# A change to a kernel

A Trainium2 kernel in Tile for eight cores. Each change is traced through the code before it is run; then its result is given, and at the end why.

## The inputs

From the reference program:

~~~python
D_MODEL = 2048
BATCH = 1
SEQ = 512
DEPTH = 1
PLE_DIM = 256
SG_HEADS = 4
SG_HEAD_DIM = 128
SG_WIDTH = SG_HEADS * SG_HEAD_DIM
SG_CHUNK = 128
SC_GROUPS = 4
SC_GROUP_DIM = 128
SC_WIDTH = SC_GROUPS * SC_GROUP_DIM
SC_KERNEL = 3
GDN_HEADS = 8
GDN_HEAD_DIM = 128
GDN_WIDTH = GDN_HEADS * GDN_HEAD_DIM
GDN_CONV = 4
GDN_CHUNK = 64
MIX_WIDTH = SG_WIDTH + SC_WIDTH + GDN_WIDTH
D_FF = 4 * D_MODEL
EPS = 1e-6
IN_SIZES = (2 * SG_WIDTH, 3 * SC_WIDTH, 3 * GDN_WIDTH, GDN_WIDTH, GDN_HEADS, GDN_HEADS)
IN_COLS = int(sum(IN_SIZES))
IN_SPLITS = [int(s) for s in np.cumsum(IN_SIZES)[:-1]]
kernel_name = "hybrid_sgu_shortconv_gdn_block"
_first_inputs = setup_float32
_narrow_inputs = setup_float32
~~~

The reference program's inputs, by name, type and shape, before any split over the cores:

~~~text
x: bfloat16 [1, 512, 2048]
p: bfloat16 [1, 1, 512, 256]
norm_mix: bfloat16 [1, 2048]
w_in: bfloat16 [1, 2048, 6672]
sg_ln_g: bfloat16 [1, 512]
sg_ln_b: bfloat16 [1, 512]
sg_w: bfloat16 [1, 4, 128, 128]
sg_b: bfloat16 [1, 4, 128]
sc_conv: bfloat16 [1, 3, 512]
gdn_conv: bfloat16 [1, 4, 3072]
gdn_a_log: bfloat16 [1, 8]
gdn_dt_bias: bfloat16 [1, 8]
gdn_norm: bfloat16 [1, 128]
out_norm_a: bfloat16 [1, 512]
out_norm_b: bfloat16 [1, 512]
w_o: bfloat16 [1, 2048, 2048]
norm_ffn: bfloat16 [1, 2048]
w_ff1: bfloat16 [1, 2048, 8192]
w_ff2: bfloat16 [1, 8192, 2048]
norm_ple: bfloat16 [1, 2048]
w_ple_gate: bfloat16 [1, 2048, 2048]
w_ple_proj: bfloat16 [1, 256, 2048]
norm_final: bfloat16 [2048]
~~~

## The kernel

This version passes the check below. Parts that the changes do not touch are left out, as marked.

~~~python
import math
from collections import deque
import numpy as np
import ml_dtypes
from concourse import mybir, bass
BF = mybir.dt.bfloat16
F32 = mybir.dt.float32
OP = mybir.AluOpType
AF = mybir.ActivationFunctionType
G8 = [list(range(8))]
ALL = ("core_a", "core_b", "hbm")
PAIR = ("core_a", "core_b")
EPS = 1e-6
def input_shard_spec():
    return {
        "p": (None, None, ALL, None),
        "sg_ln_g": (None, PAIR),
        "sg_ln_b": (None, PAIR),
        "sg_w": (None, PAIR, None, None),
        "sg_b": (None, PAIR, None),
        "sc_conv": (None, None, PAIR),
        "gdn_a_log": (None, ALL),
        "gdn_dt_bias": (None, ALL),
        "out_norm_a": (None, PAIR),
        "out_norm_b": (None, PAIR),
        "w_o": (None, None, ALL),
        "norm_ffn": (None, ALL),
        "w_ff1": (None, None, ALL),
        "w_ff2": (None, ALL, None),
    }
R_SC, R_GN, R_OA, R_OB, R_SB, R_NF, R_PLE, R_B = 0, 3, 4, 5, 6, 7, 9, 25
def constants():
    i = np.arange(128)
    I, J = i[:, None], i[None, :]
    c = {}
    c["ident"] = (I == J).astype(np.float32)
    c["ident2"] = c["ident"]
    for s in range(7):
        c["m%d" % s] = ((I >> (s + 1) == J >> (s + 1)) & ((I >> s) & 1 == 1) & ((J >> s) & 1 == 0)).astype(np.float32)
    c["tril"] = (J <= I).astype(np.float32)
    c["triu"] = (I <= J).astype(np.float32)
    c["pair"] = (I % 64 == J % 64).astype(np.float32)
    c["up"] = np.where(J > I, 1e30, 0).astype(np.float32)
    names = list(c)
    return names, np.stack([c[n] for n in names], 1).astype(ml_dtypes.bfloat16)
def kernel(tc, ins, outs):
    nc = tc.nc
    out = outs[0]
    PE, DV, AC, PO, SP = nc.tensor, nc.vector, nc.scalar, nc.gpsimd, nc.sync
    pid = SP.partition_id()
    pidv = DV.partition_id()
    pidp = PO.partition_id()
    pida = AC.partition_id()
    with tc.sbuf_pool(name="big", bufs=1) as big, tc.sbuf_pool(name="sb", bufs=1) as sb, tc.psum_pool(name="ps", bufs=1) as pp:
        BANKS = {"A": (0, 2), "B": (2, 4), "C": (6, 2)}
        def bank(name, tag, dt=F32):
            first, n = BANKS[tag]
            return pp.tile([128, 512 if dt == F32 else 1024], dt, name=name, tag=tag, bufs=n, offset=first * 2048)
        def one_bank(name, i):
            return pp.tile([128, 512], F32, name=name, offset=i * 2048)
        def st(shape, dt, name, **kw):
            return sb.tile(shape, dt, name=name, **kw)
        def at(off, shape, name, dt=BF, **kw):
            return big.tile(shape, dt, name=name, offset=off, **kw)
        def after(waiter, earlier):
            tc.add_manual_dep(waiter.ins, earlier.ins.name, mybir.DependencyInfo(mybir.DependencyClass.Sync, mybir.DependencyReason.DATA), reason="paced load")
        onesb = st([128, 128], BF, "onesb")
        DV.memset(onesb[:], 1.0)
        onec = st([128, 1], F32, "onec")
        DV.memset(onec[:], 1.0)
# ... lines 71 to 78 left out
        dumb = bank("dumb", "A")
        def keep_busy(n):
            for _ in range(n):
                PE.matmul(dumb[:], lhsT=dum[:, 0:128], rhs=dum[:], start=True, stop=True)
        with tc.manual_schedule(engines={mybir.EngineType.PE, mybir.EngineType.Activation, mybir.EngineType.DVE, mybir.EngineType.Pool}):
# ... lines 84 to 95 left out
            C = {n: cbt[:, j - 2, :] for j, n in enumerate(cn) if j >= 2}
# ... lines 97 to 99 left out
            def wload(off, col, n, name, dyn):
                t = at(off, [128, 16, n], name)
                SP.dma_start(out=t[:], in_=wbig[:, :, bass.ds(col + dyn * n, n)])
                return t
            w_ab = st([128, 16, 16], BF, "w_ab")
            SP.dma_start(out=w_ab[:], in_=wbig[:, :, 6656:6672])
            wk = at(32896, [128, 16, 128], "wk")
            for hf in range(2):
                SP.dma_start(out=wk[:, hf * 8:hf * 8 + 8, :], in_=wbig[:, hf * 8:hf * 8 + 8, bass.ds(3584 + pid * 128, 128)])
            SP.dma_start(out=cbt[:], in_=cbd[:, 2:, :])
            SP.dma_start(out=prmG[:], in_=ins["gdn_conv"][0].rearrange("j (s h c) -> j s h c", s=3, h=8)[:, :, bass.ds(pid, 1), :].rearrange("j s o c -> j s (o c)"))
            wv = wload(32896 + 8192, 4608, 128, "wv", pid)
            wq = wload(32896 + 4096, 2560, 128, "wq", pid)
# ... lines 113 to 115 left out
            for j in range(2):
                SP.dma_start(out=wsg[:, :, j, :], in_=wbig[:, :, bass.ds(512 * j + hp * 128, 128)])
            wsc = at(65792, [128, 16, 3, 128], "wsc")
            for j in (1, 2, 0):
                SP.dma_start(out=wsc[:, :, j, :], in_=wbig[:, :, bass.ds(1024 + 512 * j + hp * 128, 128)])
            xown = st([128, 4, 256], BF, "xown")
            SP.dma_start(out=xown[:], in_=ins["x"][0].rearrange("(t p) c -> p t c", p=128)[:, :, bass.ds(pid * 256, 256)])
            wo = at(78080, [128, 16, 256], "wo")
            SP.dma_start(out=wo[:], in_=ins["w_o"][0].rearrange("(k p) c -> p k c", p=128))
            wf1 = [at(86272 + 8192 * i, [128, 16, 256], "wf1_%d" % i) for i in range(4)]
            def load_ff1(i):
                return SP.dma_start(out=wf1[i][:], in_=ins["w_ff1"][0].rearrange("(k p) c -> p k c", p=128)[:, :, i * 256:(i + 1) * 256])
            load_ff1(0)
            load_ff1(1)
            nfb = st([128, 2, 512], BF, "nfb")
            for hf in range(2):
                SP.dma_start(out=nfb[hf * 64:hf * 64 + 64, :, :], in_=ins["norm_final"][:].rearrange("(b h c) -> h b c", b=2, h=2)[hf].partition_broadcast(64))
            dtb = st([128, 2], BF, "dtb")
            PO.dma_start(out=dtb[:, 0:1], in_=ins["gdn_dt_bias"][:, :].partition_broadcast(128).rearrange("p a b -> p (a b)"))
            PO.dma_start(out=dtb[:, 1:2], in_=ins["gdn_a_log"][:, :].partition_broadcast(128).rearrange("p a b -> p (a b)"))
            prmB = st([R_B, 128], BF, "prmB")
            PO.dma_start(out=prmB[R_SC:R_SC + 3, :], in_=ins["sc_conv"][0])
            PO.dma_start(out=prmB[R_GN:R_GN + 1, :], in_=ins["gdn_norm"][:, :])
            PO.dma_start(out=prmB[R_OA:R_OA + 1, :], in_=ins["out_norm_a"][:, :])
            PO.dma_start(out=prmB[R_OB:R_OB + 1, :], in_=ins["out_norm_b"][:, :])
            PO.dma_start(out=prmB[R_SB:R_SB + 1, :], in_=ins["sg_b"][0])
            PO.dma_start(out=prmB[R_NF:R_NF + 2, :], in_=ins["norm_ffn"][0].rearrange("(r c) -> r c", c=128))
            PO.dma_start(out=prmB[R_PLE:R_PLE + 16, :], in_=ins["norm_ple"][0].rearrange("(r c) -> r c", c=128))
            ones32 = st([128, 128], F32, "ones32")
            DV.memset(ones32[:], 1.0)
# ... lines 146 to 149 left out
            eal = st([128, 1], F32, "eal")
            AC.activation(out=eal[:], in_=dtb[:, 1:2], func=AF.Exp)
            def rsq(o, i):
                PO.tensor_tensor(out=o, in0=i, in1=mhalf[:, 0:o.shape[-1]], op=OP.pow)
            def param_cols(prm, n, name, tag="A"):
                b = bank(name + "b", tag, BF)
                PE.transpose(b[:, 0:n], prm[:], ident[0:n, 0:n])
                t = st([128, n], F32, name)
                DV.tensor_copy(out=t[:], in_=b[:, 0:n])
                return t
            pcA = param_cols(prmA, 16, "pcA")
            sqx = at(139520, [128, 16, 512], "sqx")
# ... lines 162 to 164 left out
            for i in range(4):
                for j in range(4):
                    k = 4 * i + j
                    src = xT[i][:, j, :]
                    if j == 1 or j == 3:
                        AC.activation(out=sqx[:, k, :], in_=src, func=AF.Square)
                    else:
                        (DV if j == 0 else PO).tensor_tensor(out=sqx[:, k, :], in0=src, in1=src, op=OP.mult)
                    DV.tensor_scalar(out=xnT[:, k, 2:514], in0=src, scalar1=pcA[:, k:k + 1], scalar2=None, op0=OP.mult)
                for j in (0, 1, 3, 2):
                    for t in range(4):
                        PE.matmul(ssb[:, t:t + 1], lhsT=sqx[:, 4 * i + j, t * 128:(t + 1) * 128], rhs=onesb[:, 0:1], start=False, stop=(i == 3 and j == 2 and t == 3))
                keep_busy(4 if i < 3 else 1)
            ab = bank("ab", "C")
            def ab_mm(i):
                for k in range(16):
                    PE.matmul(ab[:, i * 16:i * 16 + 16], lhsT=xnT[:, k, 2 + i * 128:2 + i * 128 + 128], rhs=w_ab[:, k, :], start=(k == 0), stop=(k == 15))
            for i in range(4):
                ab_mm(i)
            sst = st([128, 4], F32, "sst")
            DV.tensor_scalar(out=sst[:], in0=ssb[:, 0:4], scalar1=1.0 / 2048, scalar2=EPS, op0=OP.mult, op1=OP.add)
            rx = st([128, 4], F32, "rx")
            rsq(rx[:], sst[:])
            sgw_raw = st([128, 128], BF, "sgw_raw")
            PO.dma_start(out=sgw_raw[:], in_=ins["sg_w"][0, 0])
            lnb = st([128, 2, 128], BF, "lnb")
            PO.dma_start(out=lnb[:, 0, :], in_=ins["sg_ln_g"][:, :].partition_broadcast(128).rearrange("p a b -> p (a b)"))
            PO.dma_start(out=lnb[:, 1, :], in_=ins["sg_ln_b"][:, :].partition_broadcast(128).rearrange("p a b -> p (a b)"))
            pt = st([64, 256], BF, "pt")
            PO.dma_start(out=pt[:], in_=ins["p"][0, 0])
            xh = at(57472, [128, 16, 258], "xh")
            tha = (pida % 2) * 256
            th_ = (pidp % 2) * 256
            def xh_copy(q):
                AC.copy(out=xh[:, q * 4:q * 4 + 4, :], in_=xnT[:, q * 4:q * 4 + 4, bass.ds(tha, 258)])
            xh_copy(0)
            xh_copy(1)
            def rows_diag(r, n):
                dd = at(147712, [128, 4, 128], "rsd", tag="rsd", bufs=2)
                for c in range(n):
                    DV.tensor_scalar(out=dd[:, c, :], in0=ident, scalar1=r[:, c:c + 1], scalar2=None, op0=OP.mult)
                return dd
            def rows_mm(dd, n, name, tag):
                w = bank(name + "rw", tag)
                for c in range(n):
                    PE.matmul(w[:, c * 128:(c + 1) * 128], lhsT=onesb[:], rhs=dd[:, c, :], start=True, stop=True)
                return w
            def sum_cols(sq, n, name, tag):
                b = bank(name + "ss", tag)
                for c in range(n):
                    PE.matmul(b[:, c:c + 1], lhsT=sq[:, c * 128:(c + 1) * 128], rhs=onesb[:, 0:1], start=True, stop=True)
                return b[:, 0:n]
            dgc = st([128, 15, 128], BF, "dgc")
            rdx = rows_diag(rx, 4)
# ... lines 219 to 244 left out
            def need(key):
                while key not in V:
                    fill(0.01 - owed[0])
            def later(cost, f):
                todo.append((cost, f))
            V = {}
            def mm_job(name, n_mm, cost, mm, tag="A"):
                def step(i):
                    def f():
                        if i == 0:
                            V[name] = bank(name, tag)
                        mm(V[name], i)
                    return f
                return [(cost, step(i)) for i in range(n_mm)]
            def proj_job(w, name):
                return mm_job(name, 16, 0.263, lambda b, k: PE.matmul(b[:], lhsT=w[:, k, :], rhs=xnT[:, k, 2:514], start=(k == 0), stop=(k == 15)))
            def silu2(y, name):
                th = at(143616, [128, 512], "th", tag="th", bufs=2)
                AC.activation(out=th[:], in_=y, func=AF.Tanh, scale=0.5)
                o = st([128, 512], BF, name)
                DV.scalar_tensor_tensor(out=o[:], in0=th[:], scalar=1.0, in1=y, op0=OP.add, op1=OP.mult)
                return o
            def pre_(name):
                pre = st([128, 515], BF, "pre", tag="pre", bufs=2)
                DV.memset(pre[:, 0:3], 0.0)
                DV.tensor_tensor(out=pre[:, 3:515], in0=V[name + "p"][:], in1=rrow[:, 2:514], op=OP.mult)
                V[name + "pre"] = pre
            def cv_(s, name):
                pre = V[name + "pre"]
                cv = bank(name + "cv", "A")
                for j in range(4):
                    PE.matmul(cv[:], lhsT=dgc[:, 4 * s + j, :], rhs=pre[:, j:j + 512], start=(j == 0), stop=(j == 3))
                V[name + "2"] = silu2(cv[:], name + "2")
            def sq_(name):
                sq = at(145664, [128, 512], "sq", tag="sq", bufs=2)
                AC.activation(out=sq[:], in_=V[name + "2"][:], func=AF.Square)
                V[name + "sq"] = sq
            def tok(src, name, tag):
                b = bank(name, tag, BF)
                for c in range(4):
                    PE.transpose(b[:, c * 128:(c + 1) * 128], src[:, c * 128:(c + 1) * 128], ident)
                return b[:, 0:512].rearrange("p (c d) -> p c d", c=4)
            def bc(col):
                return col.unsqueeze(2).broadcast_to([128, 4, 128])
            CH = [slice(c * 128, (c + 1) * 128) for c in range(4)]
# ... lines 290 to 299 left out
            def vt_():
                vt = tok(V["v2"], "vt", "C")
                DV.tensor_tensor(out=vk[:, :, 0:128], in0=vt, in1=bc(V["hbr"][:]), op=OP.mult)
                V["vt"] = vt
            def q_ss():
                b = sum_cols(V["qsq"][:], 4, "q", "C")
                bq = st([128, 4], F32, "bq")
                DV.tensor_scalar(out=bq[:], in0=b, scalar1=4 * EPS, scalar2=128 * EPS, op0=OP.add, op1=OP.mult)
                V["bq"] = bq
# ... lines 309 to 323 left out
            def uv_mm(b, i):
                n, k = i // 16, i % 16
                PE.matmul(b[:, n * 256:(n + 1) * 256], lhsT=xh[:, k, 2 + n * 128:2 + n * 128 + 128], rhs=wsg[:, k, :, :].rearrange("p a b -> p (a b)"), start=(k == 0), stop=(k == 15))
# ... lines 327 to 348 left out
                    PO.tensor_scalar(out=dgc[:, 12 + j, :], in0=ident, scalar1=V["pcB"][:, R_SC + j:R_SC + j + 1], scalar2=None, op0=OP.mult)
# ... lines 350 to 360 left out
                DV.tensor_scalar(out=zg[:], in0=z2[:], scalar1=V["pcB"][:, R_GN:R_GN + 1], scalar2=0.5, op0=OP.mult, op1=OP.mult)
# ... lines 362 to 392 left out
            def sc_mm(j):
                lo, n = (2, 256) if j == 0 else (0, 258)
                return mm_job("scp%d" % j, 16, 0.134, lambda b, k: PE.matmul(b[:, 0:n], lhsT=wsc[:, k, j, :], rhs=xh[:, k, lo:258], start=(k == 0), stop=(k == 15)))
# ... lines 396 to 410 left out
                    DV.scalar_tensor_tensor(out=ya[:], in0=fb[:, n * 128:(n + 1) * 128], scalar=V["pcB"][:, R_SB:R_SB + 1], in1=V["g2"][:, n, 0, :], op0=OP.add, op1=OP.mult)
# ... lines 412 to 425 left out
            def yat_():
                b = bank("yaT", "C")
                for n in range(2):
                    PE.matmul(b[:, n * 128:(n + 1) * 128], lhsT=V["ya"][n][:], rhs=V["da"][n][:], start=True, stop=True)
                AC.activation(out=ysg[:], in_=b[:, 0:256], func=AF.Copy, scale=V["pcB"][:, R_OA:R_OA + 1])
            def sc1_():
                gcs_ = st([128, 258], BF, "gcs")
                DV.tensor_tensor(out=gcs_[:], in0=V["scp1"][:, 0:258], in1=V["rh2"][:], op=OP.mult)
                V["gcs"] = gcs_
            def sc2_():
                gm = st([128, 258], BF, "gm")
                DV.tensor_tensor(out=gm[:], in0=V["scp2"][:, 0:258], in1=V["gcs"][:], op=OP.mult)
                V["gm"] = gm
# ... lines 439 to 458 left out
            def y_ss():
                b = sum_cols(V["ybq"][:], 2, "y", "C")
                v = st([128, 2], F32, "yv")
                DV.tensor_scalar(out=v[:], in0=b, scalar1=1.0 / 128, scalar2=EPS, op0=OP.mult, op1=OP.add)
                rsq(v[:], v[:])
                V["ydd"] = rows_diag(v, 2)
            def y_out():
                w = rows_mm(V["ydd"], 2, "y", "C")
                DV.scalar_tensor_tensor(out=ysc[:], in0=V["yb"][:], scalar=V["pcB"][:, R_OB:R_OB + 1], in1=w[:, 0:256], op0=OP.mult, op1=OP.mult)
# ... lines 468 to 526 left out
            UT = [None, None]
            def mask(e, s):
                e.tensor_tensor(out=nM[s][:], in0=negA[:], in1=C["m%d" % s].unsqueeze(1).broadcast_to([128, 4, 128]), op=OP.mult)
# ... lines 530 to 548 left out
            def scal_a():
                DV.tensor_tensor(out=gd[:], in0=gcol[:, 4:8], in1=gcol[:, 0:4], op=OP.subtract)
                AC.activation(out=egc[:, 0:8], in_=gcol[:], func=AF.Exp)
                AC.activation(out=egc[:, 8:12], in_=gd[:], func=AF.Exp)
                AC.activation(out=erow[:], in_=grow[:], func=AF.Exp)
            def scal_b():
                DV.tensor_tensor(out=bex[:], in0=beta[:], in1=egc[:, 0:4], op=OP.mult)
                DV.tensor_tensor(out=bex[:], in0=bex[:], in1=kr2[:], op=OP.mult)
                DV.scalar_tensor_tensor(out=hbr[:], in0=beta[:], scalar=0.5, in1=kr[:], op0=OP.mult, op1=OP.mult)
                V["hbr"] = hbr
            def kt_():
                V["kt"] = tok(k2_, "kt", "C")
            def kbe_():
                DV.tensor_tensor(out=vk[:, :, 128:256], in0=V["kt"], in1=bc(bex[:]), op=OP.mult)
            def ktail_():
                DV.tensor_tensor(out=ktail[:], in0=V["kt"], in1=bc(egc[:, 8:12]), op=OP.mult)
            extra = deque([scal_a, scal_b, kt_, kbe_, ktail_])
            Ws = [None, None]
            def half(name, i):
                return pp.tile([128, 512], F32, name=name, tag="inv%d" % i, bufs=1, offset=(2 + i) * 2048)
# ... lines 569 to 601 left out
            U = [UT[c // 2][:, 0, (c % 2) * 128:(c % 2) * 128 + 128] for c in range(4)]
# ... lines 603 to 619 left out
            xc = ex.__enter__()
            def send(j, src):
                xc.remote_dma_broadcast_einops(yA[j][:], src[:], remote_sem=xc.sems[j], repeat="R p f -> S p R f")
                order.append(j)
            S = [None] * 4
# ... lines 625 to 630 left out
            def s_first(c):
                sb_[c] = bank("sb%d" % c, "B")
                PE.matmul(sb_[c][:, 0:128], lhsT=ktail[:, c, :], rhs=sol[:, c, 0:128], start=True, stop=(c == 0))
# ... lines 634 to 642 left out
            def v_part(c):
                vb = bank("vn%d" % c, "B")
                PE.matmul(vb[:, 0:128], lhsT=nkcdT[:, CH[c]], rhs=S[c][:], start=True, stop=True)
                DV.tensor_tensor(out=vnew[:, c, :], in0=vb[:, 0:128], in1=sol[:, c, 0:128], op=OP.add)
            def mn_part(c):
                b = bank("mn%d" % c, "B")
                PE.matmul(b[:, 0:128], lhsT=sol[:, c, 128:256], rhs=ktail[:, c, :], start=True, stop=True)
                AC.activation(out=mn[:, CH[c]], in_=b[:, 0:128], func=AF.Copy, scale=-1.0)
# ... lines 651 to 672 left out
            def o_norm_c(h):
                w = rows_mm(V["odd%d" % h], 2, "o%d" % h, "B")
                yc[h] = st([128, 256], BF, "yc%d" % h)
                DV.tensor_tensor(out=yc[h][:], in0=w[:, 0:256], in1=V["og%d" % h][:], op=OP.mult)
# ... lines 677 to 708 left out
            for j in order:
                xc.wait_inc(xc.sems[j], 16, acquire=[yA[j][:]])
            ex.__exit__(None, None, None)
            pcB = V["pcB"]
            hg = at(135424, [128, 2, 512], "hg")
            hr = at(137472, [128, 8, 2, 64], "hr")
            h2 = [bank("h2_%d" % c, "C") for c in range(2)]
            CT = [slice(0, 128), slice(128, 256)]
            for ct in range(2):
                PE.matmul(h2[ct][:], lhsT=rrow[:, 0:1].broadcast_to([128, 128]), rhs=wo[:, 0:2, :], start=True, stop=False)
                for i in range(4):
                    PE.matmul(h2[ct][:, CH[i]], lhsT=xown[:, i, CT[ct]], rhs=ident, start=False, stop=False)
            def wo_part(j, ct, last):
                if j < 2:
                    for k in range(8):
                        PE.matmul(h2[ct][:, j * 256:j * 256 + 256], lhsT=wo[:, 8 + k, CT[ct]], rhs=yA[j][:, k, :], start=False, stop=(last and k == 7))
                else:
                    for k in range(4):
                        PE.matmul(h2[ct][:], lhsT=wo[:, 4 * (j - 2) + k, CT[ct]], rhs=yA[j][:, 2 * k:2 * k + 2, :], start=False, stop=(last and k == 3))
            for j in order[:3]:
                for ct in range(2):
                    wo_part(j, ct, False)
            hA = [at(119040 + 8192 * c, [128, 8, 512], "hA%d" % c) for c in range(2)]
            hT = st([128, 16, 64], BF, "hT")
            with tc.collective(replica_groups=G8, shared_outs=[hA[0][:], hA[1][:], hT[:]], sems=3) as cc:
                for ct in range(2):
                    wo_part(order[3], ct, True)
                    AC.activation(out=hg[:, ct, :], in_=h2[ct][:], func=AF.Copy, scale=pcB[:, R_NF + ct:R_NF + ct + 1])
                    cc.remote_dma_broadcast_einops(hA[ct][:], hg[:, ct, :], remote_sem=cc.sems[ct], repeat="R p f -> S p R f")
                    DV.tensor_copy(out=hr[:, :, ct, :], in_=h2[ct][:].rearrange("p (s t) -> p s t", s=8))
                cc.remote_dma_broadcast_einops(hT[:].rearrange("p (r a) f -> p r a f", a=2), hr[:], remote_sem=cc.sems[2], rearrange="R p S a f -> S p R a f")
                for ct in range(2):
                    cc.wait_inc(cc.sems[ct], 16, acquire=[hA[ct][:]])
                cc.wait_inc(cc.sems[2], 16, acquire=[hT[:]])
            hid = at(135424, [128, 8, 512], "hid")
            def ff1_part(b, m, ct):
                first = None
                for r in range(8):
                    i_ = PE.matmul(b[:], lhsT=wf1[m // 2][:, 2 * r + ct, (m % 2) * 128:(m % 2) * 128 + 128], rhs=hA[ct][:, r, :], start=(ct == 0 and r == 0), stop=(ct == 1 and r == 7))
                    first = first or i_
                return first
            def ff1_end(b, m):
                r = st([128, 512], BF, "rl1", tag="rl1", bufs=2)
                AC.activation(out=r[:], in_=b[:], func=AF.Relu)
                DV.tensor_tensor(out=hid[:, m, :], in0=r[:], in1=r[:], op=OP.mult)
            wf2 = [at(4096 * k, [128, 2048], "wf2_%d" % k) for k in range(8)]
            wg = [at((32896 if k < 8 else 86272) + 4096 * (k % 8), [128, 2048], "wg%d" % k) for k in range(16)]
            wp = at(65792, [128, 2, 2048], "wp")
            def load_gate(k):
                after(SP.dma_start(out=wg[k][:], in_=ins["w_ple_gate"][0, k * 128:(k + 1) * 128, :]), firsts[0])
            fb1 = [one_bank("f1_%d" % m, m) for m in range(4)]
            firsts = [ff1_part(fb1[m], m, 0) for m in range(4)]
            after(load_ff1(2), firsts[0])
            after(load_ff1(3), firsts[0])
            for k in range(8):
                after(SP.dma_start(out=wf2[k][:], in_=ins["w_ff2"][0, k * 128:(k + 1) * 128, :]), firsts[0])
            after(SP.dma_start(out=wp[:], in_=ins["w_ple_proj"][0].rearrange("(k p) c -> p k c", p=128)), firsts[0])
            for k in range(8):
                load_gate(k)
            for m in range(4):
                ff1_part(fb1[m], m, 1)
                ff1_end(fb1[m], m)
            for k in range(8, 12):
                load_gate(k)
            hq = at(82176, [128, 16, 64], "hq")
            PO.tensor_tensor(out=hq[:], in0=hT[:], in1=hT[:], op=OP.mult)
            b = one_bank("hss", 6)
            for k in range(16):
                PE.matmul(b[0:64, 0:1], lhsT=hq[:, k, :], rhs=onesb[:, 0:1], start=(k == 0), stop=(k == 15))
            rv = st([64, 1], F32, "rv")
            DV.tensor_scalar(out=rv[:], in0=b[0:64, 0:1], scalar1=1.0 / 2048, scalar2=EPS, op0=OP.mult, op1=OP.add)
            DV.reciprocal(out=rv[:], in_=rv[:])
            rdg = st([64, 64], F32, "rdg")
            DV.tensor_scalar(out=rdg[:], in0=ident[0:64, 0:64], scalar1=rv[:], scalar2=None, op0=OP.mult)
            b = one_bank("r2b", 7)
            PE.matmul(b[:, 0:64], lhsT=ones32[0:64, :], rhs=rdg[:], start=True, stop=True)
            r2 = st([128, 64], F32, "r2")
            DV.tensor_copy(out=r2[:], in_=b[:, 0:64])
            b = pp.tile([128, 1024], BF, name="ptp", offset=6 * 2048)
            for k in range(2):
                PE.transpose(b[:, k * 64:(k + 1) * 64], pt[:, k * 128:(k + 1) * 128], ident[0:64, 0:64])
            pT = st([128, 2, 64], BF, "pT")
            DV.tensor_copy(out=pT[:].rearrange("p a b -> p (a b)"), in_=b[:, 0:128])
            for m in range(4, 8):
                b = one_bank("f1_%d" % m, m - 4)
                ff1_part(b, m, 0)
                ff1_part(b, m, 1)
                ff1_end(b, m)
                if m == 5:
                    load_gate(12)
                    load_gate(13)
            load_gate(14)
            load_gate(15)
            pj = at(78080, [128, 2, 512], "pj")
            for bb in range(2):
                b = one_bank("pjb%d" % bb, 6 + bb)
                for k in range(2):
                    for hf in range(2):
                        c0 = bb * 1024 + hf * 512
                        PE.matmul(b[hf * 64:hf * 64 + 64, :], lhsT=pT[:, k, :], rhs=wp[:, k, c0:c0 + 512], start=(k == 0), stop=(k == 1), tile_position=(0, hf * 64))
                AC.activation(out=pj[:, bb, :], in_=b[:], func=AF.Copy, scale=0.5)
            PIECES = [(0, 4), (4, 4), (8, 4), (12, 2), (14, 2)]
            snd = [at(143616 + 1024 * lo, [128, 8, n, 64], "snd%d" % q) for q, (lo, n) in enumerate(PIECES)]
            rcv = [at(119040 + 1024 * lo, [128, 8, n, 64], "rcv%d" % q) for q, (lo, n) in enumerate(PIECES)]
            h3 = at(73984, [128, 16, 64], "h3")
            h3g = at(76032, [128, 16, 64], "h3g")
            gt = [one_bank("gt%d" % i, 4 + i) for i in range(2)]
            ht = [one_bank("ht%d" % i, 6 + i) for i in range(2)]
            pair = st([128, 128], F32, "pair")
            PO.tensor_copy(out=pair[:], in_=C["pair"])
            def ff2_cols(q, j):
                lo, n = PIECES[q]
                b = pp.tile([128, 512], F32, name="f2", tag="f2", bufs=3, offset=0)
                c0 = (lo + j) * 128
                for k in range(8):
                    PE.matmul(b[:], lhsT=wf2[k][:, c0:c0 + 128], rhs=hid[:, k, :], start=(k == 0), stop=(k == 7))
                o = snd[q][:, :, j, :]
                src = b[:].rearrange("p (s t) -> p s t", s=8)
                AC.copy(out=o, in_=src)
                if j == n - 1:
                    cc.remote_dma_broadcast_einops(rcv[q][:], snd[q][:], remote_sem=cc.sems[q], rearrange="R p S a f -> S p R a f")
                    cc.wait_inc(cc.sems[q], 16, acquire=[rcv[q][:]])
            def sum_piece(q):
                lo, n = PIECES[q]
                b = one_bank("f2s%d" % q, 3)
                for r in range(8):
                    PE.matmul(b[:, 0:n * 64], lhsT=ident, rhs=rcv[q][:, r, :, :], start=(r == 0), stop=(r == 7))
                t = at(84224, [128, 4, 64], "h3t", F32, tag="h3t", bufs=2)
                ks = slice(lo, lo + n)
                DV.tensor_tensor(out=t[:, 0:n, :], in0=b[:, 0:n * 64].rearrange("p (a f) -> p a f", a=n), in1=r2[:].unsqueeze(1).broadcast_to([128, n, 64]), op=OP.mult)
                DV.tensor_tensor(out=h3[:, ks, :], in0=t[:, 0:n, :], in1=hT[:, ks, :], op=OP.add)
                DV.tensor_tensor(out=h3g[:, ks, :], in0=h3[:, ks, :], in1=pcB[:, R_PLE + lo:R_PLE + lo + n].unsqueeze(2).broadcast_to([128, n, 64]), op=OP.mult)
            def gate_piece(q):
                lo, n = PIECES[q]
                for k in range(lo, lo + n):
                    hf = (k // 4) % 2
                    PE.matmul(ht[k // 8][hf * 64:hf * 64 + 64, (k % 4) * 128:(k % 4) * 128 + 128], lhsT=h3[:, k, :], rhs=ident, start=True, stop=True, tile_position=(0, hf * 64))
                for k in range(lo, lo + n):
                    for bb in range(2):
                        for hf in range(2):
                            c0 = bb * 1024 + hf * 512
                            PE.matmul(gt[bb][hf * 64:hf * 64 + 64, :], lhsT=h3g[:, k, :], rhs=wg[k][:, c0:c0 + 512], start=(k == 0), stop=(k == 15), tile_position=(0, hf * 64))
            with tc.collective(replica_groups=G8, shared_outs=[r[:] for r in rcv], sems=len(PIECES)) as cc:
                for q, j in ((0, 0), (0, 1), (0, 2), (0, 3), (1, 0), (1, 1)):
                    ff2_cols(q, j)
                sum_piece(0)
                ff2_cols(1, 2)
                gate_piece(0)
                ff2_cols(1, 3)
                ff2_cols(2, 0)
                ff2_cols(2, 1)
                sum_piece(1)
                ff2_cols(2, 2)
                gate_piece(1)
                ff2_cols(2, 3)
                ff2_cols(3, 0)
                ff2_cols(3, 1)
                sum_piece(2)
                ff2_cols(4, 0)
                ff2_cols(4, 1)
                gate_piece(2)
            sum_piece(3)
            gate_piece(3)
            sum_piece(4)
            gate_piece(4)
            def toknorm(src, name, bk):
                s2 = st([128, 2], F32, name + "s")
                for bb in range(2):
                    AC.activation(out=st([128, 512], BF, "jk", tag="jk")[:], in_=src[bb], func=AF.Square, accum_out=s2[:, bb:bb + 1])
                b = one_bank(name, bk)
                PE.matmul(b[:, 0:2], lhsT=pair[:], rhs=s2[:], start=True, stop=True)
                t = st([128, 2], F32, name + "t")
                DV.tensor_copy(out=t[:], in_=b[:, 0:2])
                v = st([128, 1], F32, name + "v")
                DV.tensor_tensor(out=v[:], in0=t[:, 0:1], in1=t[:, 1:2], op=OP.add)
                DV.tensor_scalar(out=v[:], in0=v[:], scalar1=1.0 / 2048, scalar2=EPS, op0=OP.mult, op1=OP.add)
                rsq(v[:], v[:])
                return v
            r3 = toknorm([ht[0][:], ht[1][:]], "n3", 0)
            r3h = st([128, 1], F32, "r3h")
            DV.tensor_scalar(out=r3h[:], in0=r3[:], scalar1=0.5, scalar2=None, op0=OP.mult)
            h4 = at(82176, [128, 2, 512], "h4", F32)
            for bb in range(2):
                tg = st([128, 512], BF, "tg", tag="tg", bufs=2)
                AC.activation(out=tg[:], in_=gt[bb][:], func=AF.Tanh, scale=r3h[:])
                DV.scalar_tensor_tensor(out=tg[:], in0=tg[:], scalar=1.0, in1=pj[:, bb, :], op0=OP.add, op1=OP.mult)
                DV.tensor_tensor(out=h4[:, bb, :], in0=ht[bb][:], in1=tg[:], op=OP.add)
            r4 = toknorm([h4[:, 0, :], h4[:, 1, :]], "n4", 1)
            fo = at(80128, [128, 2, 512], "fo")
            fA = [at(119040 + 8192 * bb, [128, 8, 512], "fA%d" % bb) for bb in range(2)]
            ov_ = out[0].rearrange("(r t) (b h c) -> h b t r c", r=8, b=2, h=2)
            with tc.collective(replica_groups=G8, shared_outs=[fA[0][:], fA[1][:]], sems=2) as cc:
                for bb in range(2):
                    DV.scalar_tensor_tensor(out=fo[:, bb, :], in0=h4[:, bb, :], scalar=r4[:], in1=nfb[:, bb, :], op0=OP.mult, op1=OP.mult)
                    cc.remote_dma_broadcast_einops(fA[bb][:], fo[:, bb, :], remote_sem=cc.sems[bb], repeat="R p f -> S p R f")
                    cc.wait_inc(cc.sems[bb], 16, acquire=[fA[bb][:]])
            for bb in range(2):
                for hf in range(2):
                    (SP if hf else AC).dma_start(out=ov_[hf, bb], in_=fA[bb][hf * 64:hf * 64 + 64, :, :])
~~~

## The check

Each version is built for the chip and then run in the instruction-level simulator with its race detector on. The run must end, and the outputs must be finite and agree with the reference within bounds. A version can fail by a data race, a semaphore race, a deadlock, NaN or inf, wrong values, a read of memory that it has not written, or a refusal by the build. The simulator fills memory that was never written with NaN and refuses most reads of bytes that still belong to an earlier tile. Tile gives a tile its slot at its first write; tiles of one tag take their slots in the order in which the code first writes them, while other ready work may be reordered; a deadlock over slots is found when the kernel is built. The race detector takes semaphore waits and drains, with what follows from them, as order. Queue order serves between TensorE's matmuls and transposes, except in the row-tile case below; on another engine it does not order a compute instruction's write after an earlier compute instruction's read, whatever the distance. It also counts as data races, when nothing orders them, two engines on one PSUM bank and 32-partition quadrant, reads included; two matmuls from different row tiles of one tiling mode into one bank and quadrant; and two Pool instructions in which different Q7 cores both read or both write the same 16 partitions, the cores being counted from each operand's start partition. A wait on an engine's compute instruction covers its earlier compute instructions. Most reads of SBUF or PSUM bytes last written under another tensor's name are refused, padding included.

## Change 1, to the kernel above

~~~diff
--- before.py
+++ after.py
@@ -13,7 +13,6 @@
 EPS = 1e-6
 def input_shard_spec():
     return {
-        "p": (None, None, ALL, None),
         "sg_ln_g": (None, PAIR),
         "sg_ln_b": (None, PAIR),
         "sg_w": (None, PAIR, None, None),
@@ -39,7 +38,7 @@
         c["m%d" % s] = ((I >> (s + 1) == J >> (s + 1)) & ((I >> s) & 1 == 1) & ((J >> s) & 1 == 0)).astype(np.float32)
     c["tril"] = (J <= I).astype(np.float32)
     c["triu"] = (I <= J).astype(np.float32)
-    c["pair"] = (I % 64 == J % 64).astype(np.float32)
+    c["pair"] = (I % 32 == J % 32).astype(np.float32)
     c["up"] = np.where(J > I, 1e30, 0).astype(np.float32)
     names = list(c)
     return names, np.stack([c[n] for n in names], 1).astype(ml_dtypes.bfloat16)
@@ -127,9 +126,9 @@
                 return SP.dma_start(out=wf1[i][:], in_=ins["w_ff1"][0].rearrange("(k p) c -> p k c", p=128)[:, :, i * 256:(i + 1) * 256])
             load_ff1(0)
             load_ff1(1)
-            nfb = st([128, 2, 512], BF, "nfb")
-            for hf in range(2):
-                SP.dma_start(out=nfb[hf * 64:hf * 64 + 64, :, :], in_=ins["norm_final"][:].rearrange("(b h c) -> h b c", b=2, h=2)[hf].partition_broadcast(64))
+            nfb = st([128, 512], BF, "nfb")
+            for q in range(4):
+                SP.dma_start(out=nfb[q * 32:q * 32 + 32, :], in_=ins["norm_final"][q * 512:(q + 1) * 512].partition_broadcast(32))
             dtb = st([128, 2], BF, "dtb")
             PO.dma_start(out=dtb[:, 0:1], in_=ins["gdn_dt_bias"][:, :].partition_broadcast(128).rearrange("p a b -> p (a b)"))
             PO.dma_start(out=dtb[:, 1:2], in_=ins["gdn_a_log"][:, :].partition_broadcast(128).rearrange("p a b -> p (a b)"))
@@ -191,7 +190,8 @@
             PO.dma_start(out=lnb[:, 0, :], in_=ins["sg_ln_g"][:, :].partition_broadcast(128).rearrange("p a b -> p (a b)"))
             PO.dma_start(out=lnb[:, 1, :], in_=ins["sg_ln_b"][:, :].partition_broadcast(128).rearrange("p a b -> p (a b)"))
             pt = st([64, 256], BF, "pt")
-            PO.dma_start(out=pt[:], in_=ins["p"][0, 0])
+            for h in range(2):
+                PO.dma_start(out=pt[h * 32:h * 32 + 32, :], in_=ins["p"][0, 0, bass.ds(pidp * 32 + h * 256, 32), :])
             xh = at(57472, [128, 16, 258], "xh")
             tha = (pida % 2) * 256
             th_ = (pidp % 2) * 256
@@ -735,7 +735,7 @@
                     wo_part(order[3], ct, True)
                     AC.activation(out=hg[:, ct, :], in_=h2[ct][:], func=AF.Copy, scale=pcB[:, R_NF + ct:R_NF + ct + 1])
                     cc.remote_dma_broadcast_einops(hA[ct][:], hg[:, ct, :], remote_sem=cc.sems[ct], repeat="R p f -> S p R f")
-                    DV.tensor_copy(out=hr[:, :, ct, :], in_=h2[ct][:].rearrange("p (s t) -> p s t", s=8))
+                    DV.tensor_copy(out=hr[:, :, ct, :].rearrange("p s (h t) -> p h s t", h=2), in_=h2[ct][:].rearrange("p (h s t) -> p h s t", h=2, s=8))
                 cc.remote_dma_broadcast_einops(hT[:].rearrange("p (r a) f -> p r a f", a=2), hr[:], remote_sem=cc.sems[2], rearrange="R p S a f -> S p R a f")
                 for ct in range(2):
                     cc.wait_inc(cc.sems[ct], 16, acquire=[hA[ct][:]])
@@ -756,6 +756,9 @@
             wp = at(65792, [128, 2, 2048], "wp")
             def load_gate(k):
                 after(SP.dma_start(out=wg[k][:], in_=ins["w_ple_gate"][0, k * 128:(k + 1) * 128, :]), firsts[0])
+            dumb2 = one_bank("dumb2", 5)
+            for _ in range(6):
+                PE.matmul(dumb2[:], lhsT=wo[:, 0, 0:128], rhs=wo[:, 0:2, :], start=True, stop=True)
             fb1 = [one_bank("f1_%d" % m, m) for m in range(4)]
             firsts = [ff1_part(fb1[m], m, 0) for m in range(4)]
             after(load_ff1(2), firsts[0])
@@ -772,6 +775,11 @@
                 load_gate(k)
             hq = at(82176, [128, 16, 64], "hq")
             PO.tensor_tensor(out=hq[:], in0=hT[:], in1=hT[:], op=OP.mult)
+            def f1_full(m):
+                b = one_bank("f1_%d" % m, m - 4)
+                ff1_part(b, m, 0)
+                ff1_part(b, m, 1)
+                ff1_end(b, m)
             b = one_bank("hss", 6)
             for k in range(16):
                 PE.matmul(b[0:64, 0:1], lhsT=hq[:, k, :], rhs=onesb[:, 0:1], start=(k == 0), stop=(k == 15))
@@ -780,6 +788,7 @@
             DV.reciprocal(out=rv[:], in_=rv[:])
             rdg = st([64, 64], F32, "rdg")
             DV.tensor_scalar(out=rdg[:], in0=ident[0:64, 0:64], scalar1=rv[:], scalar2=None, op0=OP.mult)
+            f1_full(4)
             b = one_bank("r2b", 7)
             PE.matmul(b[:, 0:64], lhsT=ones32[0:64, :], rhs=rdg[:], start=True, stop=True)
             r2 = st([128, 64], F32, "r2")
@@ -789,119 +798,154 @@
                 PE.transpose(b[:, k * 64:(k + 1) * 64], pt[:, k * 128:(k + 1) * 128], ident[0:64, 0:64])
             pT = st([128, 2, 64], BF, "pT")
             DV.tensor_copy(out=pT[:].rearrange("p a b -> p (a b)"), in_=b[:, 0:128])
-            for m in range(4, 8):
-                b = one_bank("f1_%d" % m, m - 4)
-                ff1_part(b, m, 0)
-                ff1_part(b, m, 1)
-                ff1_end(b, m)
-                if m == 5:
-                    load_gate(12)
-                    load_gate(13)
+            f1_full(5)
+            load_gate(12)
+            load_gate(13)
+            f1_full(6)
+            f1_full(7)
             load_gate(14)
             load_gate(15)
             pj = at(78080, [128, 2, 512], "pj")
-            for bb in range(2):
-                b = one_bank("pjb%d" % bb, 6 + bb)
+            for h in range(2):
+                b = one_bank("pjb%d" % h, 6 + h)
                 for k in range(2):
-                    for hf in range(2):
-                        c0 = bb * 1024 + hf * 512
-                        PE.matmul(b[hf * 64:hf * 64 + 64, :], lhsT=pT[:, k, :], rhs=wp[:, k, c0:c0 + 512], start=(k == 0), stop=(k == 1), tile_position=(0, hf * 64))
-                AC.activation(out=pj[:, bb, :], in_=b[:], func=AF.Copy, scale=0.5)
-            PIECES = [(0, 4), (4, 4), (8, 4), (12, 2), (14, 2)]
-            snd = [at(143616 + 1024 * lo, [128, 8, n, 64], "snd%d" % q) for q, (lo, n) in enumerate(PIECES)]
-            rcv = [at(119040 + 1024 * lo, [128, 8, n, 64], "rcv%d" % q) for q, (lo, n) in enumerate(PIECES)]
+                    for q in range(4):
+                        PE.matmul(b[q * 32:q * 32 + 32, :], lhsT=pT[:, k, h * 32:h * 32 + 32], rhs=wp[:, k, q * 512:(q + 1) * 512], start=(k == 0), stop=(k == 1), tile_position=(0, q * 32))
+                AC.activation(out=pj[:, h, :], in_=b[:], func=AF.Copy, scale=0.5)
+            PIECES = [[(0, 8), (8, 8)], [(0, 6), (6, 6), (12, 2), (14, 2)]]
+            snd = [[at(143616 + 512 * lo, [128, 8, n, 32], "snd%d%d" % (h, q)) for q, (lo, n) in enumerate(PIECES[h])] for h in range(2)]
+            rcv = [[at(119040 + 8192 * h + 512 * lo, [128, 8, n, 32], "rcv%d%d" % (h, q)) for q, (lo, n) in enumerate(PIECES[h])] for h in range(2)]
+            fA = [at(151808, [128, 8, 512], "fA0"), None]
             h3 = at(73984, [128, 16, 64], "h3")
             h3g = at(76032, [128, 16, 64], "h3g")
+            fo = at(80128, [128, 2, 512], "fo")
+            h4 = [at(82176 + 2048 * h, [128, 512], "h4_%d" % h, F32) for h in range(2)]
             gt = [one_bank("gt%d" % i, 4 + i) for i in range(2)]
             ht = [one_bank("ht%d" % i, 6 + i) for i in range(2)]
             pair = st([128, 128], F32, "pair")
             PO.tensor_copy(out=pair[:], in_=C["pair"])
-            def ff2_cols(q, j):
-                lo, n = PIECES[q]
-                b = pp.tile([128, 512], F32, name="f2", tag="f2", bufs=3, offset=0)
-                c0 = (lo + j) * 128
+            ss3 = [None, None]
+            hs = [None, None]
+            def ff2_tile(h, j):
+                q = [i for i, (lo, n) in enumerate(PIECES[h]) if lo <= j < lo + n][0]
+                lo, n = PIECES[h][q]
+                b = pp.tile([128, 512], F32, name="f2", tag="f2", bufs=2, offset=0)
                 for k in range(8):
-                    PE.matmul(b[:], lhsT=wf2[k][:, c0:c0 + 128], rhs=hid[:, k, :], start=(k == 0), stop=(k == 7))
-                o = snd[q][:, :, j, :]
-                src = b[:].rearrange("p (s t) -> p s t", s=8)
-                AC.copy(out=o, in_=src)
-                if j == n - 1:
-                    cc.remote_dma_broadcast_einops(rcv[q][:], snd[q][:], remote_sem=cc.sems[q], rearrange="R p S a f -> S p R a f")
-                    cc.wait_inc(cc.sems[q], 16, acquire=[rcv[q][:]])
-            def sum_piece(q):
-                lo, n = PIECES[q]
-                b = one_bank("f2s%d" % q, 3)
-                for r in range(8):
-                    PE.matmul(b[:, 0:n * 64], lhsT=ident, rhs=rcv[q][:, r, :, :], start=(r == 0), stop=(r == 7))
-                t = at(84224, [128, 4, 64], "h3t", F32, tag="h3t", bufs=2)
-                ks = slice(lo, lo + n)
-                DV.tensor_tensor(out=t[:, 0:n, :], in0=b[:, 0:n * 64].rearrange("p (a f) -> p a f", a=n), in1=r2[:].unsqueeze(1).broadcast_to([128, n, 64]), op=OP.mult)
-                DV.tensor_tensor(out=h3[:, ks, :], in0=t[:, 0:n, :], in1=hT[:, ks, :], op=OP.add)
-                DV.tensor_tensor(out=h3g[:, ks, :], in0=h3[:, ks, :], in1=pcB[:, R_PLE + lo:R_PLE + lo + n].unsqueeze(2).broadcast_to([128, n, 64]), op=OP.mult)
-            def gate_piece(q):
-                lo, n = PIECES[q]
+                    PE.matmul(b[:, 0:256], lhsT=wf2[k][:, j * 128:(j + 1) * 128], rhs=hid[:, k, h * 256:h * 256 + 256], start=(k == 0), stop=(k == 7))
+                AC.copy(out=snd[h][q][:, :, j - lo, :], in_=b[:, 0:256].rearrange("p (s t) -> p s t", s=8))
+                if j == lo + n - 1:
+                    sem = cc.sems[2 * h + q]
+                    cc.remote_dma_broadcast_einops(rcv[h][q][:], snd[h][q][:], remote_sem=sem, rearrange="R p S a f -> S p R a f")
+                    cc.wait_inc(sem, 16, acquire=[rcv[h][q][:]])
+            def sum_piece(h, q):
+                lo, n = PIECES[h][q]
+                w = n * 32
+                src = rcv[h][q][:].rearrange("p r a f -> p r (a f)")
+                rb = r2[:, h * 32:h * 32 + 32].unsqueeze(1).broadcast_to([128, n, 32])
+                ks, fs = slice(lo, lo + n), slice(h * 32, h * 32 + 32)
+                last = h == 1 and q >= 2
+                t = at(71936, [128, 8, 32], "h3t", F32, tag="h3t")
+                if last:
+                    b = one_bank("f2s%d" % q, 3)
+                    for r in range(8):
+                        PE.matmul(b[:, 0:w], lhsT=ident, rhs=src[:, r, :], start=(r == 0), stop=(r == 7))
+                    sm = b[:, 0:w].rearrange("p (a f) -> p a f", a=n)
+                else:
+                    t1 = at(65792, [128, 4, 256], "t1", F32, tag="t1")
+                    DV.tensor_tensor(out=t1[:, :, 0:w], in0=src[:, 0:4, :], in1=src[:, 4:8, :], op=OP.add)
+                    t2 = at(69888, [128, 2, 256], "t2", F32, tag="t2")
+                    DV.tensor_tensor(out=t2[:, :, 0:w], in0=t1[:, 0:2, 0:w], in1=t1[:, 2:4, 0:w], op=OP.add)
+                    DV.tensor_tensor(out=t[:, 0:n, :].rearrange("p a f -> p (a f)"), in0=t2[:, 0, 0:w], in1=t2[:, 1, 0:w], op=OP.add)
+                    sm = t[:, 0:n, :]
+                DV.tensor_tensor(out=t[:, 0:n, :], in0=sm, in1=rb, op=OP.mult)
+                DV.tensor_tensor(out=h3[:, ks, fs], in0=t[:, 0:n, :], in1=hT[:, ks, fs], op=OP.add)
+                DV.tensor_tensor(out=h3g[:, ks, fs], in0=h3[:, ks, fs], in1=pcB[:, R_PLE + lo:R_PLE + lo + n].unsqueeze(2).broadcast_to([128, n, 32]), op=OP.mult)
+                if q == 0:
+                    hs[h] = at(72960, [128, 16, 32], "hs", tag="hs")
+                    ss3[h] = one_bank("ss3_%d" % h, 2)
+                (DV if last else PO).tensor_tensor(out=hs[h][:, ks, :], in0=h3[:, ks, fs], in1=h3[:, ks, fs], op=OP.mult)
+            def gate_piece(h, q):
+                lo, n = PIECES[h][q]
+                fs = slice(h * 32, h * 32 + 32)
                 for k in range(lo, lo + n):
-                    hf = (k // 4) % 2
-                    PE.matmul(ht[k // 8][hf * 64:hf * 64 + 64, (k % 4) * 128:(k % 4) * 128 + 128], lhsT=h3[:, k, :], rhs=ident, start=True, stop=True, tile_position=(0, hf * 64))
+                    for qq in range(4):
+                        PE.matmul(gt[h][qq * 32:qq * 32 + 32, :], lhsT=h3g[:, k, fs], rhs=wg[k][:, qq * 512:(qq + 1) * 512], start=(k == 0), stop=(k == 15), tile_position=(0, qq * 32))
                 for k in range(lo, lo + n):
-                    for bb in range(2):
-                        for hf in range(2):
-                            c0 = bb * 1024 + hf * 512
-                            PE.matmul(gt[bb][hf * 64:hf * 64 + 64, :], lhsT=h3g[:, k, :], rhs=wg[k][:, c0:c0 + 512], start=(k == 0), stop=(k == 15), tile_position=(0, hf * 64))
-            with tc.collective(replica_groups=G8, shared_outs=[r[:] for r in rcv], sems=len(PIECES)) as cc:
-                for q, j in ((0, 0), (0, 1), (0, 2), (0, 3), (1, 0), (1, 1)):
-                    ff2_cols(q, j)
-                sum_piece(0)
-                ff2_cols(1, 2)
-                gate_piece(0)
-                ff2_cols(1, 3)
-                ff2_cols(2, 0)
-                ff2_cols(2, 1)
-                sum_piece(1)
-                ff2_cols(2, 2)
-                gate_piece(1)
-                ff2_cols(2, 3)
-                ff2_cols(3, 0)
-                ff2_cols(3, 1)
-                sum_piece(2)
-                ff2_cols(4, 0)
-                ff2_cols(4, 1)
-                gate_piece(2)
-            sum_piece(3)
-            gate_piece(3)
-            sum_piece(4)
-            gate_piece(4)
-            def toknorm(src, name, bk):
-                s2 = st([128, 2], F32, name + "s")
-                for bb in range(2):
-                    AC.activation(out=st([128, 512], BF, "jk", tag="jk")[:], in_=src[bb], func=AF.Square, accum_out=s2[:, bb:bb + 1])
-                b = one_bank(name, bk)
-                PE.matmul(b[:, 0:2], lhsT=pair[:], rhs=s2[:], start=True, stop=True)
-                t = st([128, 2], F32, name + "t")
-                DV.tensor_copy(out=t[:], in_=b[:, 0:2])
-                v = st([128, 1], F32, name + "v")
-                DV.tensor_tensor(out=v[:], in0=t[:, 0:1], in1=t[:, 1:2], op=OP.add)
-                DV.tensor_scalar(out=v[:], in0=v[:], scalar1=1.0 / 2048, scalar2=EPS, op0=OP.mult, op1=OP.add)
+                    for qq in range(4):
+                        PE.matmul(ss3[h][qq * 32:qq * 32 + 32, 0:1], lhsT=hs[h][:, k, :], rhs=onesb[:, 0:1], start=(k == 0), stop=(k == 15), tile_position=(0, qq * 32))
+                for k in range(lo, lo + n):
+                    qq = k // 4
+                    PE.matmul(ht[h][qq * 32:qq * 32 + 32, (k % 4) * 128:(k % 4) * 128 + 128], lhsT=h3[:, k, fs], rhs=ident, start=True, stop=True, tile_position=(0, qq * 32))
+            E_ = {}
+            def ep_a(h):
+                v = st([128, 1], F32, "r3h%d" % h)
+                DV.tensor_scalar(out=v[:], in0=ss3[h][:, 0:1], scalar1=4.0 / 2048, scalar2=4 * EPS, op0=OP.mult, op1=OP.add)
                 rsq(v[:], v[:])
-                return v
-            r3 = toknorm([ht[0][:], ht[1][:]], "n3", 0)
-            r3h = st([128, 1], F32, "r3h")
-            DV.tensor_scalar(out=r3h[:], in0=r3[:], scalar1=0.5, scalar2=None, op0=OP.mult)
-            h4 = at(82176, [128, 2, 512], "h4", F32)
-            for bb in range(2):
+                E_["r3h"] = v
+            def ep_b(h):
                 tg = st([128, 512], BF, "tg", tag="tg", bufs=2)
-                AC.activation(out=tg[:], in_=gt[bb][:], func=AF.Tanh, scale=r3h[:])
-                DV.scalar_tensor_tensor(out=tg[:], in0=tg[:], scalar=1.0, in1=pj[:, bb, :], op0=OP.add, op1=OP.mult)
-                DV.tensor_tensor(out=h4[:, bb, :], in0=ht[bb][:], in1=tg[:], op=OP.add)
-            r4 = toknorm([h4[:, 0, :], h4[:, 1, :]], "n4", 1)
-            fo = at(80128, [128, 2, 512], "fo")
-            fA = [at(119040 + 8192 * bb, [128, 8, 512], "fA%d" % bb) for bb in range(2)]
-            ov_ = out[0].rearrange("(r t) (b h c) -> h b t r c", r=8, b=2, h=2)
-            with tc.collective(replica_groups=G8, shared_outs=[fA[0][:], fA[1][:]], sems=2) as cc:
-                for bb in range(2):
-                    DV.scalar_tensor_tensor(out=fo[:, bb, :], in0=h4[:, bb, :], scalar=r4[:], in1=nfb[:, bb, :], op0=OP.mult, op1=OP.mult)
-                    cc.remote_dma_broadcast_einops(fA[bb][:], fo[:, bb, :], remote_sem=cc.sems[bb], repeat="R p f -> S p R f")
-                    cc.wait_inc(cc.sems[bb], 16, acquire=[fA[bb][:]])
-            for bb in range(2):
-                for hf in range(2):
-                    (SP if hf else AC).dma_start(out=ov_[hf, bb], in_=fA[bb][hf * 64:hf * 64 + 64, :, :])
+                AC.activation(out=tg[:], in_=gt[h][:], func=AF.Tanh, scale=E_["r3h"][:])
+                DV.scalar_tensor_tensor(out=tg[:], in0=tg[:], scalar=1.0, in1=pj[:, h, :], op0=OP.add, op1=OP.mult)
+                DV.tensor_tensor(out=h4[h][:], in0=ht[h][:], in1=tg[:], op=OP.add)
+            def ep_c(h):
+                s4 = st([128, 1], F32, "s4_%d" % h)
+                AC.activation(out=st([128, 512], BF, "jk", tag="jk")[:], in_=h4[h][:], func=AF.Square, accum_out=s4[:])
+                E_["s4"] = s4
+            def ep_d(h):
+                b = one_bank("n4_%d" % h, 3)
+                PE.matmul(b[:, 0:1], lhsT=pair[:], rhs=E_["s4"][:], start=True, stop=True)
+                v = st([128, 1], F32, "r4_%d" % h)
+                DV.tensor_scalar(out=v[:], in0=b[:, 0:1], scalar1=1.0 / 2048, scalar2=EPS, op0=OP.mult, op1=OP.add)
+                rsq(v[:], v[:])
+                E_["r4"] = v
+            def ep_e(h):
+                DV.scalar_tensor_tensor(out=fo[:, h, :], in0=h4[h][:], scalar=E_["r4"][:], in1=nfb[:], op0=OP.mult, op1=OP.mult)
+                sem = cc.sems[6 if h == 0 else 0]
+                cc.remote_dma_broadcast_einops(fA[h][:], fo[:, h, :], remote_sem=sem, repeat="R p f -> S p R f")
+                cc.wait_inc(sem, 16, acquire=[fA[h][:]])
+            def ep_f(h):
+                ov = out[0, h * 256:(h + 1) * 256, :].rearrange("(r t) (q c) -> q t r c", r=8, q=4)
+                for q in range(4):
+                    (SP if q % 2 == 0 or h == 0 else AC).dma_start(out=ov[q], in_=fA[h][q * 32:q * 32 + 32, :, :])
+            with tc.collective(replica_groups=G8, shared_outs=[r[:] for rr in rcv for r in rr] + [fA[0][:]], sems=7) as cc:
+                for j in range(16):
+                    ff2_tile(0, j)
+                    if j == 13:
+                        sum_piece(0, 0)
+                for j in range(6):
+                    ff2_tile(1, j)
+                    if j == 3:
+                        sum_piece(0, 1)
+                gate_piece(0, 0)
+                gate_piece(0, 1)
+                ep_a(0)
+                ff2_tile(1, 6)
+                ff2_tile(1, 7)
+                ep_b(0)
+                ff2_tile(1, 8)
+                ff2_tile(1, 9)
+                ep_c(0)
+                sum_piece(1, 0)
+                ff2_tile(1, 10)
+                ep_d(0)
+                ff2_tile(1, 11)
+                ep_e(0)
+                ff2_tile(1, 12)
+                ff2_tile(1, 13)
+                gate_piece(1, 0)
+                ff2_tile(1, 14)
+                sum_piece(1, 1)
+                ff2_tile(1, 15)
+                gate_piece(1, 1)
+                for q in (2, 3):
+                    sum_piece(1, q)
+                    gate_piece(1, q)
+            ep_f(0)
+            fA[1] = at(119040, [128, 8, 512], "fA1")
+            with tc.collective(replica_groups=G8, shared_outs=[fA[1][:]], sems=1) as cc:
+                ep_a(1)
+                ep_b(1)
+                ep_c(1)
+                ep_d(1)
+                ep_e(1)
+            ep_f(1)
~~~

### Trace

1. The hunks, in order.
 - Spec: `"p"` loses its sharding.
 - Constants: `pair` goes from period 64 to 32.
 - `nfb` becomes [128,512], filled by four DMAs of 32 partitions.
 - `pt` gets two Pool-queue DMAs at a `pidp` offset.
 - `hr` is filled through a "p h s t" view.
 - `dumb2`: six matmuls into bank 5, reading `wo`.
 - `f1_full` repackages m=4..7; m=4 now comes before `r2b`.
 - `pj` uses four 32-column tiles, banks 6 and 7.
 - The tail is rewritten in token halves: `snd`, `rcv`, `fA`, `t1`, `t2`, `h3t`, `hs`, `h4`, `ss3` (bank 2), `f2` (banks 0-1), `f2s` and `n4` (bank 3), `gt` (4, 5), `ht` (6, 7), 7 semaphores, then a second collective with one.

2. Token map. Does each core see one set of tokens everywhere? `hr[s, ct, h*32+t]` takes column `h*256 + s*32 + t` of `h2`. `pt` row h*32+t is row `pidp*32 + h*256 + t` of the now whole `p` (512 rows; maximum 7*32+256+32 = 512, in bounds). `ff2_tile(h, j)` streams `hid[:, k, h*256:h*256+256]` and splits it as s=8, t=32. The output view `(r t)` over `out[0, h*256:...]` gives h*256+r*32+t. All four agree. For core 7, h=1, t=31 each gives 511.

3. Channel map. `gt`, `pj` and `ht` put channel q*512+c at partition q*32+t. For `ht`, k=13 gives qq=3 and columns 128..255, so channel 1536+128, which is 13*128. `nfb` rows q*32.. hold `norm_final[q*512:(q+1)*512]`, and the store uses "(q c)". `pair` with period 32 sums the four partitions of one token, so `r4` is formed from the mean over 2048. Whether omitted lines also use `C["pair"]` is not visible; the printed tail is its only printed use.

4. Scale of r3h. Previously 0.5·(ss/2048+EPS)^-0.5. Now `scalar1=4.0 / 2048, scalar2=4 * EPS`, then pow -1/2, gives the same. Squares rounded to bf16 and summed over 2048 change it negligibly.

5. Address map in `big`.
 - `t1` 65792+4096 = 69888; `t2` +2048 = 71936; `h3t` +1024 = 72960; `hs` +1024 = 73984.
 - `h3` to 76032, `h3g` to 78080, `pj` to 80128, `fo` to 82176, two `h4` to 86272, where the upper `wg` begin.
 - The first four overlay `wp` (65792..73984), last read by the `pj` matmuls, which come earlier in the code.
 - `rcv`: h=0 at 119040..127232, h=1 to 135424, where `hid` starts.
 - `snd` 143616..151808; `fA0` 151808..160000, the old top of `snd`. No growth; `nfb` shrinks.

6. The two `snd` halves share addresses. Can the copy for (1,0) overwrite bytes that send (0,0) is still reading? They are separate tiles, so `snd10` gets its bytes at its first `AC.copy`, after the releases of what overlaps. `snd11` covers tiles 6..11, 146688..149760, overlapping both `snd00` and `snd01`, and waits for both. Could that wait cycle? Sends (0,0) and (0,1) are issued at j=7 and j=15 of h=0, and their destinations are disjoint `rcv` bytes offered at entry. Neither needs a later instruction. It costs at most time.

7. `fA[0]` is received inside the first collective while `snd` is live. The regions meet at 151808 without overlap. `fA[1]` at 119040..127232 lies over `rcv[0][*]`, read last in `sum_piece(0, *)`, and is offered only by the second collective, created after those reads. `rcv[1]` starts at 127232, untouched.

8. Semaphores. `cc.sems[2 * h + q]` gives 0, 1 for h=0 and 2, 3, 4, 5 for h=1; `fA0` uses 6. Seven, all distinct, each with one send and one `wait_inc(..., 16)`. In `ep_e(1)` the name `cc` is the second collective and index 0 exists. No sharing.

9. PSUM accumulation. In `gate_piece` the four column tiles write one bank but different quadrants; `start=(k == 0)` clears only that quadrant's bits, as the Trainium skill's PSUM page measures. `gt`, `ss3` and `ht` lie in different banks, so the open groups across pieces survive. `ht` restarts its bank × quadrant for every k, but that clears bits, not data, and nothing accumulates there. K is 128 everywhere, so no second row tile appears. All 128 rows of `ss3[:, 0:1]` are written before `ep_a`.

10. Bank reuse. `ss3_1` is first written in `gate_piece(1,0)`, after `ep_a(0)` has read `ss3_0`. Bank 3 goes f1_7, n4_0, f2s2, f2s3, n4_1, each read by DVE before its successor in the code. Bank 5: `dumb2` precedes `gt1`. Bank 6: hss, ptp, pjb0, ht0, each consumed first. Does `dumb2` read freed weights? `wo` at 78080 is next overlaid by `hq` and then `pj`, both later in the code, so they wait. `f1_4` in bank 0 follows the relu of m=0.

11. `sum_piece` at its extremes. (0,0): n=8, w=256, fills `t1[:, :, 0:256]`. (1,0): n=6, w=192, reads only the 192 columns just written in `t1`, `t2` and `t`. (1,2): n=2, w=64, sums in PSUM through `ident`. The DVE operations have at most one PSUM input. Pool touches only SBUF (`hs`, `rsq`), always from partition 0, so its cores keep their partitions.

12. Single-slot `hs`. `hs[1]` is first written by Pool in `sum_piece(1,0)` and needs the `ss3[0]` matmuls finished; both h=0 `gate_piece` calls stand earlier in the PE stream. Those need `hs[0]` columns 8..15 from `sum_piece(0,1)`, called after j=3, before them. For pieces 2 and 3 of h=1, DVE writes other columns of the same tile. No cycle.

13. Cross-engine loop around h=1. PE runs gate(0,*), tiles 6, 7, 8, 9, 10, then the `n4_0` matmul. Tile 10 reuses the `f2` slot of tile 8, so it needs AC's copy 8, which follows `tanh` of `ep_b(0)`. That needs `gt[0]` and `r3h`, done earlier. `n4_0` needs AC's Square, which follows copy 9; it needs DVE's h4, placed before `sum_piece(1,0)` on DVE. If the waits sit on Pool's queue, each follows its own send on every core, and no send needs a later Pool instruction: send (1,1) at tile 11 stands behind `rsq` of `ep_d(0)`, which depends on earlier work only. No deadlock.

14. Weight overlays. `load_gate(12)` and `(13)` cover `wf1[2]`, last read by m=5, and follow `f1_full(5)`; 14 and 15 follow `f1_full(7)`. Order kept.

15. Legality of new operands. The `hr` view is partition plus three free dims with shapes matching on both sides. The Pool-queue load with a register offset is on the DRAM side only. Column tiles at 0/32/64/96 match the output start partitions, as the Trainium skill's TensorE page requires. The `p r (a f)` views merge contiguous dims. `ep_f` maps [32,8,512] to [32,8,512] and the eight stores are disjoint.

16. Weighing. No fault found. The riskiest new access is the copy into `snd10` over `snd00` inside one open collective; separate tiles order it by release, and the send at j=7 has no later dependency. Residual risk lies in how the builder releases a remote send's source and in omitted uses of `pair`. The forecast is a pass.

Verdict before the run: it passes the check (chance of passing: 82 in 100).

### Result

The version passed the check.

## Why change 1 passed

A near version deadlocked:

~~~text
concourse.bass_interp.DeadlockException: Deadlock detected!
Tile qp_589 (needed by I-590, InstMatmult from kernel.py::260) is waiting for a slot of tag 'A' of pool 'ps' (bufs=2); all of that tag's slots are held by dumb_123, vp_511.
If the tiles on a line above must be live at the same time, raise bufs= for their tag or give some of them another tag.
If tiles on the same bytes must be live at the same time, give one of them other bytes, for example with offset= or a larger ring window.
Core 0, ins I-591, InstMatmult from kernel.py::260 deadlocked waiting for instruction I-590, InstMatmult from kernel.py::260 to start in instruction I-591
[cut]
~~~

From that version to this one (the hunks that bear on the fault; 5 others are left out):

~~~diff
--- before.py
+++ after.py
@@ -757,5 +757,7 @@
             def load_gate(k):
                 after(SP.dma_start(out=wg[k][:], in_=ins["w_ple_gate"][0, k * 128:(k + 1) * 128, :]), firsts[0])
-            keep_busy(6)
+            dumb2 = one_bank("dumb2", 5)
+            for _ in range(6):
+                PE.matmul(dumb2[:], lhsT=wo[:, 0, 0:128], rhs=wo[:, 0:2, :], start=True, stop=True)
             fb1 = [one_bank("f1_%d" % m, m) for m in range(4)]
             firsts = [ff1_part(fb1[m], m, 0) for m in range(4)]
~~~

The likeliest break was the six added warm-up matmuls. In this version they write `dumb2 = one_bank("dumb2", 5)`, a tile of its own, and read `wo`, which is still in place there.

The near version called `keep_busy(6)` at that point. That writes `dumb`, made by `bank("dumb", "A")`, one of only two slots of tag A. A late use keeps `dumb`'s slot until after that use. The message says so: `qp_589` waits for a slot of tag 'A', "held by dumb_123, vp_511". The late `dumb` matmuls stand on TensorE behind the `qp` matmuls, which need a slot. The other holder, `vp`, is likely held in turn by work that stands behind the blocked `qp` matmuls; its queue order lies in left-out lines. That a tile holds its slot until its last access comes from the message and the build rules; that TensorE keeps code order here comes from `tc.manual_schedule`, whose engines include `mybir.EngineType.PE`. The build found it, so nothing reached a chip.

The other five differing hunks are not printed here. The message points at none of them, and whether their old form would also fail was not run.

The trace in hindsight. Right outcome, but the near version's hazard was hardly examined: step 10 places `dumb2` in bank 5 before `gt1` and checks `wo`, which does close it, without naming the tag-A slot that `dumb` would hold.

Step 9 holds one sentence that is false if it is read of the whole kernel: "K is 128 everywhere, so no second row tile appears." The `r2b` matmul uses `ones32[0:64, :]`, K 64, and the `pt` transposes have 64 partitions; for the tail's `tile_position` matmuls K is 128, so the step's conclusion about those stands.

Step 10 is wrong in a detail: it says that every bank 3 tile in its list is "read by DVE before its successor", but `f1_7` is read by ScalarE, in the Relu of `ff1_end`. That read also stands before `n4_0` in the code, so the order holds.

Step 7 correctly closes `fA[1]` over `rcv[0]`. Step 13 supposes waits may sit on Pool's queue; by default `wait_inc` executes nothing there, and later accesses of the acquired buffers wait. Step 16's doubt about `snd` release is settled for the simulator.

To carry over. When matmuls are added late that write an existing scratch PSUM tile, check which tag's slot that tile then keeps and whether tiles of the same tag are first written in between.
